# A change to a kernel

A Trainium2 kernel in Tile. Each change is traced through the code before it is run; then its result is given, and at the end why.

## The inputs

From the reference program:

~~~python
D_MODEL = 1024
BATCH = 1
SEQ = 256
DEPTH = 2
A_HEADS = 8
A_KV_HEADS = 2
A_HEAD_DIM = 64
A_WIDTH = A_HEADS * A_HEAD_DIM
IDX_HEADS = 8
IDX_DIM = 32
TOPK_MAX = 256
Q_BLOCK = 128
ROPE_THETA = 500000.0
ROPE_FRACTION = 4
SC_WIDTH = 512
SC_CONV = 3
RW_HEADS = 8
RW_HEAD_DIM = 64
RW_WIDTH = RW_HEADS * RW_HEAD_DIM
RW_W_LORA = 64
RW_A_LORA = 64
RW_G_LORA = 128
RW_IN = 3 * RW_WIDTH + RW_W_LORA + RW_A_LORA + RW_G_LORA
RW_GN_EPS = 64e-5
N_BRANCH = 3
BRANCH_WIDTH = 512
D_FF = 2816
FFN_CONV = 3
RMS_EPS = 1e-6
POS_OFFSET_MAX = 4096
IN_SIZES = (A_WIDTH, A_KV_HEADS * A_HEAD_DIM, A_KV_HEADS * A_HEAD_DIM,
            IDX_HEADS * IDX_DIM, IDX_DIM, IDX_HEADS,
            SC_WIDTH, SC_WIDTH, SC_WIDTH,
            RW_IN,
            N_BRANCH * D_MODEL)
N_IN = sum(IN_SIZES)
HEAD_DIM = 64
A_HEADS_2 = 16
A_WIDTH_2 = A_HEADS_2 * HEAD_DIM
DILATED_PAIRS = ((128, 1), (512, 4), (2048, 16))
B_HEADS = D_MODEL // (2 * HEAD_DIM)
B_V_DIM = 2 * HEAD_DIM
def setup_inputs(seed=0):
    out = dict(first_inputs(seed))
    for name, value in second_inputs(seed + 1).items():
        if name != "x":
            out[name + "_2"] = value
    return out
def setup_inputs(seed=0):
    import zlib
    import numpy as np
    out = dict(_drawn_inputs(seed))
    spreads = {}
    factors = {'b_gate': 5.366,
     'rw_k_k': 6.414,
     'rw_ln_w': 4.995,
     'rw_ln_b': 3.936,
     'norm_w_2': 4.013,
     'lambda_k1_2': 3.194,
     'subln_w_2': 8.0}
    for name, (base, spread) in spreads.items():
        noise = np.random.default_rng([zlib.crc32(name.encode()), seed]).standard_normal(out[name].shape)
        drawn = base * np.exp(spread * noise) if base else spread * noise
        out[name] = jnp.asarray(drawn.astype(out[name].dtype))
    for name, factor in factors.items():
        out[name] = (out[name] * factor).astype(out[name].dtype)
    return out
~~~

## The kernel

This version passes the check below. Parts that the changes do not touch are left out, as marked.

~~~python
import math
from contextlib import ExitStack
import numpy as np
import concourse.bass as bass
import concourse.tile as tile
from concourse import mybir
from concourse._compat import with_exitstack
F32 = mybir.dt.float32
F32R = mybir.dt.float32r
I32 = mybir.dt.int32
AF = mybir.ActivationFunctionType
ALU = mybir.AluOpType
AX = mybir.AxisListType
PSUM = bass.MemoryType.PSUM
S = 256
D = 1024
BIG = 1e30
SPANS = ((0, 128), (128, 256))
TUNE = {"proj": 0.632, "prep": 1.053, "score": 1.103, "solve": 0.214, "chain": 1.032, "at": 0.746, "ix": 1.283, "at0": 38.317, "bulk0": 23.772, "a1": 5.404, "lag2": 0.0, "a2": 4.976, "b2": 5.244}
def paced(g, f):
    for v in g:
        yield v if callable(v) else v * f
THETA = np.float32(500000.0)
def _const_table():
    p = np.arange(128)
    t0, t1 = p[:, None], p[:, None] + 128
    s1, s2 = np.arange(128)[None, :], np.arange(256)[None, :]
    cols = {"ident": np.eye(128)}
    def both(f):
        return np.concatenate([f(t0, s1), f(t1, s2)], axis=1)
    def dilated(t, s):
        d = t - s
        c = (d <= 128).astype(np.float64) + (d % 4 == 0) + (d % 16 == 0)
        return np.where(d >= 0, -np.log(np.maximum(c, 1)) + np.where(c > 0, 0.0, BIG), BIG)
# ... lines 35 to 56 left out
    off, at = {}, 0
# ... lines 58 to 61 left out
CONST, COFF = _const_table()
_K = 0.703952253
RSQRT = (-2.38924456, -1.875 * _K, float(np.nextafter(np.float32(1.25 * _K ** 3), np.float32(1))), -0.375 * _K ** 5)
def interleave(*streams):
    live = [[t, g, None] for t, g in streams]
    now = 0.0
    while live:
        ready = [s for s in live if s[2] is None or s[2]()]
        s = min(ready, key=lambda s: s[0])
        if s[2] is not None:
# ... lines 72 to 82 left out
def interleave_gen(a, b):
    live = [a, b]
    while live:
        for g in list(live):
            try:
                yield next(g)
            except StopIteration:
                live.remove(g)
class Core:
    def __init__(self, ctx, tc, consts):
        self.tc, self.nc = tc, tc.nc
        nc = self.nc
        pool = lambda n, b, **k: ctx.enter_context(tc.tile_pool(name=n, bufs=b, **k))
# ... lines 96 to 101 left out
        self.at = pool("at", 2, space=PSUM)
# ... lines 103 to 105 left out
        self.ident = self.cp.tile([128, 128], F32, name="ident")
        nc.sync.dma_start(out=self.ident, in_=consts[:, 0:128])
        self.h = self.cp.tile([128, 2, D], F32, name="h")
        self.ones = self.cp.tile([128, 128], F32, name="ones")
        nc.gpsimd.memset(self.ones, 1.0)
    def tables(self):
        c = self.cp.tile([128, CONST.shape[1] - 128], F32, name="consts")
        self.nc.sync.dma_start(out=c, in_=self.consts[:, 128:])
        self.c = {k: c[:, a - 128:a - 128 + n] for k, (a, n) in COFF.items() if a}
    def slot(self, *shape, dt=F32, name="s", extra=False):
        n = int(np.prod(shape))
        v = (self.sx if extra else self.sl).tile([128, 1024], dt, tag="s4", name=name)[:, :n]
        if len(shape) == 2:
            return v.rearrange("p (a b) -> p a b", a=shape[0])
        if len(shape) == 3:
            return v.rearrange("p (a b c) -> p a b c", a=shape[0], b=shape[1])
        return v
    def temp(self, *shape, name="t"):
        n = int(np.prod(shape))
        v = self.tp.tile([128, 512], F32, tag="t2", name=name)[:, :n]
        return v.rearrange("p (a b) -> p a b", a=shape[0]) if len(shape) == 2 else v
    def bank(self, pool, *shape, name="ps"):
        n = int(np.prod(shape))
        v = pool.tile([128, 512], F32, tag=pool.name if hasattr(pool, "name") else "b", name=name)[:, :n]
        if len(shape) == 2:
            return v.rearrange("p (a b) -> p a b", a=shape[0])
        return v
    def weights(self, src, kts, cols, by_cols):
        nc = self.nc
        raw = self.wp.tile([128, 2048], F32, tag="raw", name="raw", bufs=2)
        r3 = raw[:, :kts * cols].rearrange("p (k c) -> p k c", k=kts)
        nc.sync.dma_start(out=r3, in_=src.rearrange("(k p) c -> p k c", p=128))
        parts = []
        if by_cols:
            halves = [(slice(0, kts), slice(a, a + cols // 2)) for a in (0, cols // 2)]
        else:
            m = kts if kts * cols <= 1024 else (kts + 1) // 2
            halves = [(slice(a, min(a + m, kts)), slice(0, cols)) for a in range(0, kts, m)]
        for ks, cs in halves:
            v = r3[:, ks, cs]
            k, c = v.shape[1], v.shape[2]
            hi = self.wp.tile([128, 1024], F32R, tag="whi", name="whi", bufs=3)[:, :k * c].rearrange("p (k c) -> p k c", k=k)
            lo = self.wp.tile([128, 1024], F32R, tag="wlo", name="wlo", bufs=3)[:, :k * c].rearrange("p (k c) -> p k c", k=k)
# ... lines 149 to 152 left out
    def operand(self, pairs):
        out = []
        for _ in range(pairs):
            v = self.slot(2, 2, S, dt=F32R, name="op")
            out.append((v[:, 0], v[:, 1]))
        return out
    def split(self, x, hi, lo):
        self.nc.scalar.activation(out=hi, in_=x, func=AF.Copy)
        self.nc.vector.tensor_tensor(out=lo, in0=x, in1=hi.bitcast(F32), op=ALU.subtract)
    def block(self, ps, hi, lo, x, ks, nk):
        for k in ks:
            xh, xl = x[k // 2]
            xh, xl = xh[:, k % 2], xl[:, k % 2]
            self.nc.tensor.matmul(ps, lhsT=hi[:, k], rhs=xh, start=k == 0, stop=False)
            self.nc.tensor.matmul(ps, lhsT=hi[:, k], rhs=xl, start=False, stop=False)
            self.nc.tensor.matmul(ps, lhsT=lo[:, k], rhs=xh, start=False, stop=k == nk - 1)
    def feature_pair(self, src, c0, x, nk, pool=None, between=(), ready=None):
        ps = self.bank(pool or self.mm, 2, S)
        calls = list(between)
        parts = ready or self.weights(src[:, c0:c0 + 256], nk, 256, nk > 4)
        for b in range(2):
            hi, lo = parts[b] if nk > 4 else (v[:, :, 128 * b:128 * b + 128] for v in parts[0])
            self.block(ps[:, b], hi, lo, x, range(nk), nk)
            if calls:
                calls.pop(0)()
        return ps
    def token_major(self, src, c0, n, x, nk, ready=None, between=(), first=0, tiles=False):
        calls = list(between)
        ps = [self.bank(self.mm, 512) for _ in range(2)]
        begins = list(range(first, nk, 4)) + list(range(0, first, 4))
        last = begins[-1] + min(4, nk - begins[-1]) - 1
        for k0 in begins:
            k1 = min(nk, k0 + 4)
            k = k0
            parts = ready if ready and k0 == 0 else self.weights(src[128 * k0:128 * k1, c0:c0 + n], k1 - k0, n, False)
            todo = []
            for hi, lo in parts:
                m = hi.shape[1]
                for t in range(2):
                    for i in range(m):
                        todo.append((t, k + i, hi[:, i], lo[:, i], i == m - 1 and t == 1))
                k += m
            if tiles and k0 == begins[-1]:
                todo.sort(key=lambda v: v[0])
            for t, kk, hi, lo, end in todo:
                xh, xl = (v[:, kk % 2, 128 * t:128 * t + 128] for v in x[kk // 2])
                self.nc.tensor.matmul(ps[t][:, :n], lhsT=xh, rhs=hi, start=kk == first, stop=False)
                self.nc.tensor.matmul(ps[t][:, :n], lhsT=xh, rhs=lo, start=False, stop=False)
                self.nc.tensor.matmul(ps[t][:, :n], lhsT=xl, rhs=hi, start=False, stop=kk == last)
                call = calls.pop(0) if end and calls else None
                if call:
                    call()
        return ps
    def rsqrt(self, x, scale=1.0):
        v = self.nc.vector
        p, n = x.shape
        y = self.sp.tile([128, 16], F32, tag="rsy", name="rsy", bufs=2)[:p, :n]
        a = self.sp.tile([128, 16], F32, tag="rsa", name="rsa", bufs=2)[:p, :n]
        b = self.sp.tile([128, 16], F32, tag="rsb", name="rsb", bufs=2)[:p, :n]
# ... lines 212 to 223 left out
    def rstd(self, ss, n, eps):
        self.nc.vector.tensor_scalar(out=ss, in0=ss, scalar1=1.0 / n, scalar2=eps, op0=ALU.mult, op1=ALU.add)
        self.rsqrt(ss)
        return ss
    def gains(self, w):
        nc = self.nc
        one = lambda v: v.rearrange("(r p) -> r p", p=128)
        two = lambda v: v.rearrange("l (r p) -> (l r) p", p=128)
        g = self.cp.tile([128, 66], F32, name="gains")
        def load(eng, *srcs):
            rows = self.temp(128, name="rows")
            n = 0
            for v in srcs:
                eng.dma_start(out=rows[n:n + v.shape[0]], in_=v)
                n += v.shape[0]
            return rows[0:n]
        def place(rows, a):
            n = rows.shape[0]
            ps = self.bank(self.at, n)
            nc.tensor.transpose(ps, rows, self.ident[0:n, 0:n])
            nc.vector.tensor_copy(g[:, a:a + n], ps)
        place(load(nc.scalar, two(w["norm_mix"])), 0)
# ... lines 246 to 255 left out
        yield
    def squares(self, c, src=None, out=None, ts=(0, 1)):
        for t in ts:
            x = self.h[:, t, 512 * c:512 * c + 512] if src is None else src[t][:, 512 * c:512 * c + 512]
            self.nc.scalar.activation(out=self.temp(512, name="sq"), in_=x, func=AF.Square,
                                      accum_out=(self.ss if out is None else out)[:, c, t:t + 1])
    def sums(self, name="ss"):
        return self.sp.tile([128, 2, 2], F32, tag=name, name=name)
# ... lines 264 to 267 left out
        both = self.slot(2, 2, S, name="xt")
# ... lines 269 to 279 left out
    def norm_scale(self, eps, ss=None, ts=slice(0, 2)):
        ss = self.ss if ss is None else ss
        r = self.sp.tile([128, 2], F32, tag="nr", name="nr", bufs=4)[:, ts]
        self.nc.vector.scalar_tensor_tensor(out=r, in0=ss[:, 0, ts], scalar=D * eps, in1=ss[:, 1, ts], op0=ALU.add, op1=ALU.add)
        self.rsqrt(r, D ** 0.5)
        return r
    def rows_of(self, r):
        nc = self.nc
        d = self.temp(2, 128, name="diag")
        ps = self.bank(self.at, S)
        for t in range(2):
            nc.vector.tensor_scalar(out=d[:, t], in0=self.ident, scalar1=r[:, t:t + 1], scalar2=None, op0=ALU.mult)
            nc.tensor.matmul(ps[:, 128 * t:128 * t + 128], lhsT=self.ones, rhs=d[:, t], start=True, stop=True)
        rb = self.temp(S, name="rb")
        nc.scalar.copy(rb, ps)
        return rb
    def normalise(self, rb, x):
        def pair(j):
            self.nc.vector.tensor_tensor(out=self.xt[j], in0=self.xt[j], in1=rb.unsqueeze(1).to_broadcast([128, 2, S]), op=ALU.mult)
            self.split(self.xt[j], *x[j])
        return [lambda j=j: pair(j) for j in range(4)]
    def last_half(self, w):
        def after(c):
            self.raw_half(self.g["both"], c)
            if c == 0:
                self.gb, self.sg, self.hg = self.row_gains(w["norm_final"]), self.sums("sg"), [self.slot(D, name="hg") for _ in range(2)]
            for t in range(2):
                q = slice(512 * c, 512 * c + 512)
                self.nc.vector.tensor_tensor(out=self.hg[t][:, q], in0=self.h[:, t, q], in1=self.gb[:, q], op=ALU.mult)
            self.squares(c, self.hg, self.sg)
        return after
    def row_gains(self, g):
        gb = self.slot(D, name="gb")
        self.nc.scalar.dma_start(out=gb, in_=g.partition_broadcast(128))
        return gb
    def flip_pair(self, src, j):
        ps = self.bank(self.at, 2, S)
        for a in range(2):
            for t in range(2):
                k = 2 * j + a
                self.nc.tensor.transpose(ps[:, a, 128 * t:128 * t + 128], src[t][:, 128 * k:128 * k + 128], self.ident)
        return ps
    def residual(self, src, x, nk, after, first=0, between=()):
        for c in range(0, D, 512):
            ps = self.token_major(src, c, 512, x, nk, None, () if c else between, first)
            for t in range(2):
                self.nc.vector.tensor_tensor(out=self.h[:, t, c:c + 512], in0=ps[t], in1=self.h[:, t, c:c + 512], op=ALU.add)
            after(c // 512)
    def finish(self, src, x, nk, g, out):
        nc = self.nc
        gb, hg = self.row_gains(g), [self.slot(D, name="hg") for _ in range(2)]
        self.ss = self.sums()
        for c in range(2):
            ps = self.token_major(src, 512 * c, 512, x, nk, tiles=c == 1)
            q = slice(512 * c, 512 * c + 512)
            for t in range(2):
                nc.vector.tensor_tensor(out=self.h[:, t, q], in0=ps[t], in1=self.h[:, t, q], op=ALU.add)
                self.squares(c, ts=(t,))
                nc.vector.tensor_tensor(out=hg[t][:, q], in0=self.h[:, t, q], in1=gb[:, q], op=ALU.mult)
                if c:
                    r = self.norm_scale(1e-6, ts=slice(t, t + 1))
                    nc.vector.tensor_scalar(out=hg[t][:, 0:512], in0=hg[t][:, 0:512], scalar1=r, scalar2=None, op0=ALU.mult)
                    nc.scalar.activation(out=hg[t][:, 512:D], in_=hg[t][:, 512:D], func=AF.Copy, scale=r)
                    for e, d in ((nc.sync, slice(0, 512)), (nc.scalar, slice(512, D))):
                        e.dma_start(out=out[128 * t:128 * t + 128, d], in_=hg[t][:, d])
    def rope(self, q, cc, ss):
        nc = self.nc
        rot, n = cc.shape[1], q.shape[1]
        half = rot // 2
        tmp = self.sp.tile([128, n, rot], F32, tag=f"rope{rot}", name="rope", bufs=1)
        b = lambda v: v.unsqueeze(1).to_broadcast([128, n, v.shape[1]])
        nc.vector.tensor_tensor(out=tmp[:, :, 0:half], in0=q[:, :, half:rot], in1=b(ss[:, 0:half]), op=ALU.mult)
        nc.vector.tensor_tensor(out=tmp[:, :, half:rot], in0=q[:, :, 0:half], in1=b(ss[:, half:rot]), op=ALU.mult)
        nc.vector.tensor_tensor(out=q[:, :, 0:rot], in0=q[:, :, 0:rot], in1=b(cc), op=ALU.mult)
        nc.vector.tensor_tensor(out=q[:, :, 0:rot], in0=q[:, :, 0:rot], in1=tmp, op=ALU.add)
    def softmax_pair(self, qt, kt, mask, pool):
        nc = self.nc
        ps = [self.bank(pool, 384) for _ in range(2)]
        z = self.sp.tile([128, 4], F32, tag="z", name="z", bufs=3)
        for t, (a, n) in enumerate(SPANS):
            for b in range(2):
                r = slice(64 * b, 64 * b + 64)
                nc.tensor.matmul(ps[b][:, a:a + n], lhsT=qt[r, 128 * t:128 * t + 128], rhs=kt[r, 0:n], start=True, stop=True)
        out = []
        for b in range(2):
            e = self.sp.tile([128, 384], F32, tag="e", name="e", bufs=4)
            m = self.sp.tile([128, 2], F32, tag="m", name="m", bufs=4)
# ... lines 367 to 374 left out
        return out
    def scale_rows(self, e, z, act=False):
        for t, (a, n) in enumerate(SPANS):
            if act:
                self.nc.scalar.activation(out=e[:, a:a + n], in_=e[:, a:a + n], func=AF.Copy, scale=z[:, t:t + 1])
                continue
            self.nc.vector.tensor_scalar(out=e[:, a:a + n], in0=e[:, a:a + n], scalar1=z[:, t:t + 1], scalar2=None, op0=ALU.mult)
    def pipelined(self, heads, step):
        n = len(heads)
        state = {}
        for i in range(n + 2):
            if i < n:
                state[i] = heads[i][0]()
                yield step / 3
            if 0 <= i - 2 < n:
                heads[i - 2][2](state.pop(i - 2))
                yield step / 3
            if 0 <= i - 1 < n:
                state[i - 1] = heads[i - 1][1](state[i - 1])
                yield step / 3
    def flip_probs(self, p):
        ps = self.bank(self.at, 384)
        for j in range(3):
            self.nc.tensor.transpose(ps[:, 128 * j:128 * j + 128], p[:, 128 * j:128 * j + 128], self.ident)
        pt = self.sp.tile([128, 384], F32, tag="pt", name="pt", bufs=3)
        self.nc.scalar.copy(pt, ps)
        return pt
    def apply_pair(self, out, pts, vs):
        nc = self.nc
        half = lambda b: slice(64 * b, 64 * b + 64)
        for b in range(2):
            nc.tensor.matmul(out[half(b)], lhsT=vs[b][0], rhs=pts[b][:, 0:256], start=True, stop=False)
        for b in range(2):
            nc.tensor.matmul(out[half(b), 128:256], lhsT=vs[b][1], rhs=pts[b][:, 256:384], start=False, stop=True)
class Block1:
    def __init__(self, k, w):
        self.k, self.w = k, w
        self.idx_scale = (8 ** -0.5) * (32 ** -0.5)
        self.sd = [k.cp.tile([128, 4, 128], F32, name=f"sd{i}") for i in range(2)]
        for s in self.sd:
            k.nc.gpsimd.memset(s, 0.0)
    def rope_tables(self):
        k, nc = self.k, self.k.nc
        pi = k.cp.tile([128, 2], I32, name="posi")
        nc.sync.dma_start(out=pi, in_=self.w["positions"][0].rearrange("(t p) -> p t", p=128), allow_slow_non_contiguous=True)
        pf = k.cp.tile([128, 2], F32, name="posf")
# ... lines 421 to 446 left out
        cs = k.cp.tile([128, 2, 2 * n], F32, name="cossin")
# ... lines 448 to 452 left out
    def vectors(self, l):
        k, nc, w = self.k, self.k.nc, self.w
        one = lambda v: v.rearrange("(r p) -> r p", p=128)
        two = lambda v: v.rearrange("j (r p) -> (j r) p", p=128)
# ... lines 457 to 461 left out
        for g in groups:
            rows = k.temp(128, name="rows")
            n = 0
            for name, src, m in g:
                nc.gpsimd.dma_start(out=rows[n:n + m], in_=src)
                n += m
            loads.append((rows, n, g))
        yield
        vec = k.sp.tile([128, 204], F32, tag="vec", name="vec", bufs=2)
        c0 = 0
        for rows, n, g in loads:
            ps = k.bank(k.at, 128)
            nc.tensor.transpose(ps[:, :n], rows[:n], k.ident[:n, :n])
            nc.vector.tensor_copy(vec[:, c0:c0 + n], ps[:, :n])
            c = c0
# ... lines 477 to 479 left out
            if c0 == 0:
                der = k.sp.tile([128, 52], F32, tag="der", name="der", bufs=2)
                for name, src, a, b, s, o in (("hb_gate", "b_gate", 0, 24, 0.5, 0.0), ("1-mu", "mu", 24, 38, -1.0, 1.0),
                                              ("hw0", "w0", 38, 42, 0.5, 0.0), ("ha0", "a0", 42, 46, 0.5, 0.0),
                                              ("1-k_a", "k_a", 46, 50, -1.0, 1.0)):
                    nc.vector.tensor_scalar(out=der[:, a:b], in0=out[src], scalar1=s, scalar2=o, op0=ALU.mult, op1=ALU.add)
                    out[name] = der[:, a:b]
            c0 += n
# ... lines 488 to 490 left out
    def first_heads(self, l, ready=None):
# ... lines 492 to 494 left out
        ps = k.token_major(w_in, 0, 384, k.xu, 8, ready)
        r = k.norm_scale(1e-6)
        rq = k.sp.tile([128, 2], F32, tag="rq", name="rq")
# ... lines 498 to 501 left out
        ps = k.token_major(w_in, 384, 384, k.xu, 8, None, k.normalise(k.rows_of(r), self.x))
        self.av = v = k.sp.tile([128, 2, 128], F32, tag="av", name="av", bufs=1)
# ... lines 504 to 507 left out
    def attn_project(self, l):
# ... lines 509 to 511 left out
        ix = [k.sp.tile([128, 296], F32, tag=f"ix{t}", name="ix", bufs=1) for t in range(2)]
        ps = k.token_major(w_in, 768, 296, self.x, 8)
# ... lines 514 to 516 left out
        for t in range(2):
            k.rope(qk[t].rearrange("p (h d) -> p h d", d=64), self.cc16[:, t], self.ss16[:, t])
            k.rope(ix[t][:, 0:288].rearrange("p (h d) -> p h d", d=32), self.cc8[:, t], self.ss8[:, t])
        self.ix = ix
        yield 8.0
    def indexer(self):
        k, nc = self.k, self.k.nc
        ix = self.ix
        ki4 = k.temp(2, 128, name="ki4")
        for t in range(2):
            nc.vector.tensor_copy(ki4[:, t].rearrange("p (a d) -> p a d", a=4), ix[t][:, 256:288].unsqueeze(1).to_broadcast([128, 4, 32]))
        kz = k.slot(4, S, name="kz")
        nc.gpsimd.memset(kz, 0.0)
        ps = k.bank(k.at, S)
        for t in range(2):
            nc.tensor.transpose(ps[:, 128 * t:128 * t + 128], ki4[:, t], k.ident)
        for a in range(4):
            nc.scalar.copy(kz[32 * a:32 * a + 32, a], ps[32 * a:32 * a + 32])
        ps = k.flip_pair([ix[0][:, 0:256], ix[1][:, 0:256]], 0)
        qt = k.temp(2, S, name="qiT")
        nc.scalar.copy(qt, ps)
        work = k.sp.tile([128, 384], F32, tag="isc", name="isc", bufs=1)
        for t, (c, n) in enumerate(SPANS):
            for hh in range(4):
                ps = k.bank(k.at, 2, n)
                nc.tensor.matmul(ps, lhsT=qt[:, hh // 2, 128 * t:128 * t + 128], rhs=kz[:, 2 * (hh % 2):2 * (hh % 2) + 2, 0:n],
                                 start=True, stop=True)
                rel = k.temp(2, n, name="rel")
                nc.scalar.activation(out=rel, in_=ps, func=AF.Relu)
                yield n / 128.0
                for b in range(2):
                    h = 2 * hh + b
                    first = h == 0
                    nc.vector.scalar_tensor_tensor(out=work[:, c:c + n], in0=rel[:, b], scalar=ix[t][:, 288 + h:289 + h],
                                                   in1=k.c["causal"][:, c:c + n] if first else work[:, c:c + n],
                                                   op0=ALU.mult, op1=ALU.subtract if first else ALU.add)
            best = k.sp.tile([128, 8], F32, tag="best", name="best")
# ... lines 554 to 557 left out
        mask = k.sp.tile([128, 384], F32, tag="mask", name="mask", bufs=1)
# ... lines 559 to 573 left out
        ps = k.flip_pair([kd[:, 0], kd[:, 1]], 0)
# ... lines 575 to 580 left out
            def probs(ezs):
                for ez in ezs:
                    k.scale_rows(*ez, True)
                return [k.flip_probs(e) for e, _ in ezs]
            def out(pts):
                if a == 0:
                    banks[j] = k.bank(k.pv, 2, S)
                k.apply_pair(banks[j][:, a], pts, [(v[:, 0, 64 * j:64 * j + 64], v[:, 1, 64 * j:64 * j + 64])] * 2)
                if a:
                    k.split(banks[j], *ya[j])
            return lambda: k.softmax_pair(qt[:, i], kt[:, j], mask, k.at), probs, out
        yield from k.pipelined([pair(i) for i in range(4)], 2 * TUNE["a1"])
        self.ya = ya
    def conv(self, out, x, taps, src_psum=True):
        nc = self.k.nc
        nc.scalar.activation(out=out, in_=x, func=AF.Copy, scale=taps[2])
        nc.vector.scalar_tensor_tensor(out=out[:, 1:S], in0=x[:, 0:S - 1], scalar=taps[1], in1=out[:, 1:S], op0=ALU.mult, op1=ALU.add)
        nc.vector.scalar_tensor_tensor(out=out[:, 2:S], in0=x[:, 0:S - 2], scalar=taps[0], in1=out[:, 2:S], op0=ALU.mult, op1=ALU.add)
# ... lines 599 to 619 left out
    def rw_project(self, l):
# ... lines 621 to 623 left out
        vp = self.rp.tile([128, 4, 64 + S], F32, name="vp")
        nc.gpsimd.memset(vp[:, :, 0:64], 0.0)
        lo = k.temp(2, S, name="lora")
        for j in (6, 2, 3, 0, 1, 4, 5):
            ps = k.feature_pair(w_in, 2600 + 256 * j, self.x, 8)
            for a in range(2):
                b = 2 * j + a
                z = r[:, b] if b < 4 else kx[:, b - 4] if b < 8 else vp[:, b - 8, 64:] if b < 12 else lo[:, b - 12]
                nc.scalar.activation(out=z, in_=ps[:, a], func=AF.Copy, scale=v["1-mu"][:, b:b + 1])
                nc.vector.scalar_tensor_tensor(out=z[:, 1:S], in0=ps[:, a, 0:S - 1], scalar=v["mu"][:, b:b + 1], in1=z[:, 1:S],
                                               op0=ALU.mult, op1=ALU.add)
            yield 5.2
        self.r, self.kx, self.vp, self.lo = r, kx, vp, lo
    def rw_prepare(self, l):
        k, nc, v, w = self.k, self.k.nc, self.v, self.w
# ... lines 639 to 650 left out
        two = ((sig, 0, "hw0"), (a, 64, "ha0"))
# ... lines 652 to 672 left out
        E = k.slot(4, S, name="E")
# ... lines 674 to 680 left out
        self.pc = k.sp.tile([128, 4, 4], F32, tag="pc", name="pc", bufs=1)
# ... lines 682 to 684 left out
        ps = k.bank(k.rk, 2, 8)
# ... lines 686 to 690 left out
        rt = k.sp.tile([128, 2, 8], F32, tag="rt", name="rt", bufs=1)
        nc.vector.tensor_scalar(out=rt, in0=ps, scalar1=1e-24, scalar2=None, op0=ALU.max)
        k.rsqrt(rt.rearrange("p a b -> p (a b)"))
        ps = k.bank(k.rk, S)
        for t in range(2):
            nc.tensor.transpose(ps[0:8, 128 * t:128 * t + 128], rt[:, t], k.ident)
        rs = k.sp.tile([8, S], F32, tag="rs", name="rs", bufs=1)
        nc.vector.tensor_copy(rs, ps[0:8])
# ... lines 699 to 704 left out
        yield 6.0
        ar = [k.slot(2, 4, 128, name="ar") for _ in range(2)]
        bk = [k.slot(2, 4, 128, name="bk") for _ in range(2)]
        half = lambda x, j: x[:, 2 * j:2 * j + 2].rearrange("p b t -> p (b t)").rearrange("p (c t) -> p c t", t=64)
        out = lambda x, j, s: x[j].rearrange("p b c t -> p (b c) t")[:, :, 64 * s:64 * s + 64]
        for j in range(2):
            nc.vector.scalar_tensor_tensor(out=out(ar, j, 0), in0=half(kn, j), scalar=-1.0, in1=half(sig, j), op0=ALU.mult, op1=ALU.mult)
            nc.vector.tensor_tensor(out=out(ar, j, 1), in0=half(r, j), in1=half(P, j), op=ALU.mult)
            nc.vector.tensor_tensor(out=half(kn, j), in0=half(kn, j), in1=half(a, j), op=ALU.mult)
            nc.vector.tensor_tensor(out=out(bk, j, 0), in0=half(kn, j), in1=half(iP, j), op=ALU.mult)
            for b in (2 * j, 2 * j + 1):
                nc.vector.tensor_scalar(out=a[:, b], in0=a[:, b], scalar1=v["k_a"][:, b:b + 1], scalar2=v["1-k_a"][:, b:b + 1],
                                        op0=ALU.mult, op1=ALU.add)
            nc.vector.tensor_tensor(out=half(a, j), in0=half(a, j), in1=half(kx, j), op=ALU.mult)
            nc.vector.tensor_tensor(out=out(bk, j, 1), in0=half(a, j), in1=half(iP, j), op=ALU.mult)
            for b in (2 * j, 2 * j + 1):
                nc.vector.scalar_tensor_tensor(out=kx[:, b], in0=r[:, b], scalar=v["r_k"][:, b:b + 1], in1=a[:, b], op0=ALU.mult, op1=ALU.mult)
            yield 7.0
        self.bonus = k.sp.tile([128, 2, 8], F32, tag="bonus", name="bonus", bufs=1)
        ps = k.bank(k.rk, 2, 8)
# ... lines 725 to 727 left out
        nc.vector.tensor_copy(self.bonus, ps)
        self.ar, self.bk = ar, bk
    def rw_scores(self):
        k, nc = self.k, self.k.nc
        ar, bk = self.ar, self.bk
        self.gmf = self.rp.tile([128, 32, 128], F32, name="gm")
        gm = [self.gmf[:, 8 * c:8 * c + 8] for c in range(4)]
        mask = k.c["gmask"].unsqueeze(1).to_broadcast([128, 4, 128])
        for c in range(4):
            ps = [k.bank(k.rk, 4, 128) for _ in range(2)]
            for hh in range(4):
                for p in range(2):
                    s = slice(64 * p, 64 * p + 64)
                    nc.tensor.matmul(ps[p][:, hh], lhsT=bk[hh // 2][s, hh % 2, c], rhs=ar[hh // 2][s, hh % 2, c], start=True, stop=True)
            for p in range(2):
                nc.vector.tensor_tensor(out=gm[c][:, 4 * p:4 * p + 4], in0=ps[p], in1=mask, op=ALU.mult)
            yield 2.5
        self.gm = gm
    def rw_tokens(self):
        k, nc, bk = self.k, self.k.nc, self.bk
        bkt, uv = [k.slot(2, 512, name="bkt") for _ in range(2)], [k.slot(2, 512, name="uv") for _ in range(2)]
        vt = k.slot(2, 512, name="vt")
        for c in range(4):
            ps = k.bank(k.rk, 4, 128)
            for b in range(4):
                nc.tensor.transpose(ps[:, b], bk[b // 2][:, b % 2, c], k.ident)
            nc.scalar.copy(bkt[c // 2][:, c % 2], ps.rearrange("p a b -> p (a b)"))
            ps = k.bank(k.rk, 4, 128)
            for b in range(4):
                nc.tensor.transpose(ps[:, b], self.vp[:, b, 64 * c:64 * c + 128], k.ident)
            nc.scalar.copy(uv[c // 2][64:128, c % 2], ps[64:128].rearrange("p a b -> p (a b)"))
            if c % 2:
                nc.scalar.copy(vt[:, c // 2], ps.rearrange("p a b -> p (a b)"))
            yield 1.5
        self.bkt, self.uv, self.vt = bkt, uv, vt
        self.rw_rows()
    def rw_solve(self):
        k, nc = self.k, self.k.nc
        gm = self.gm
        lb, tt, pr = k.slot(32, 32, name="lb"), k.slot(32, 32, name="tt"), k.slot(1024, name="pr")
        for i in range(2):
            q = slice(32 * i, 32 * i + 32)
            nc.vector.transpose(out=lb[q], in_=self.gmf[q, :, q].rearrange("p b t -> p t b"))
        nc.gpsimd.memset(lb[0:64].rearrange("p a b -> p (a b)")[:, 0:1024:33], 1.0)
        nc.scalar.copy(lb[64:128], lb[0:64])
        nc.gpsimd.memset(tt[:, 0:16], 0.0)
        for i in range(2):
            q = slice(64 * i, 64 * i + 64)
            nc.gpsimd.memset(tt[q, 0:16].rearrange("p a b -> p (a b)")[:, i:512:34], 1.0)
        for t in range(1, 32):
# ... lines 778 to 786 left out
        ti = self.rp.tile([64, 32, 64], F32, name="ti")
        nc.gpsimd.memset(ti, 0.0)
        for i in range(2):
            q = slice(32 * i, 32 * i + 32)
            nc.vector.transpose(out=ti[q, :, q].rearrange("p b t -> p t b"), in_=tt[q].rearrange("p j t -> p t j"))
        t1 = k.slot(32, 32, name="t1")
        nc.vector.transpose(out=t1[0:32], in_=tt[0:32])
        xs = k.slot(32, 32, name="xs")
        for h in range(2):
            ps = k.bank(k.rk, 16, 32)
            for b in range(16):
                bb = 16 * h + b
                nc.tensor.matmul(ps[32:64, b], lhsT=gm[bb // 8][0:32, bb % 8, 32:64], rhs=t1[0:32, :, bb], start=True, stop=True)
            nc.scalar.copy(xs[32:64, 16 * h:16 * h + 16], ps[32:64])
        for h in range(2):
            ps = k.bank(k.rk, 16, 32)
            for b in range(16):
                nc.tensor.matmul(ps[0:32, b], lhsT=xs[32:64, 16 * h + b], rhs=ti[32:64, 16 * h + b, 32:64], start=True, stop=True)
            nc.scalar.copy(ti[0:32, 16 * h:16 * h + 16, 32:64], ps[0:32])
        self.ti = ti
        yield 4.0
    def rw_chain(self):
        k, nc = self.k, self.k.nc
        ar, gm, bkt, uv, ti = self.ar, self.gm, self.bkt, self.uv, self.ti
        for c in range(4):
            s_old, s_new = self.sd[c % 2], self.sd[(c + 1) % 2]
            u2 = uv[c // 2][:, c % 2]
            ps = k.bank(k.rk, 8, 64)
            for hh in range(4):
                if c:
                    nc.tensor.matmul(ps[0:64, 2 * hh:2 * hh + 2], lhsT=ar[hh // 2][:, hh % 2, c, 0:64], rhs=s_old[:, hh], start=True, stop=False)
                for p in range(2):
                    h = 2 * hh + p
                    nc.tensor.matmul(ps[0:64, h], lhsT=gm[c][64:128, 4 * p + hh, 0:64], rhs=u2[64:128, 64 * h:64 * h + 64], start=c == 0, stop=c == 0 or p == 1)
            wsb = k.temp(8, 64, name="wsb")
            nc.vector.tensor_copy(wsb[0:64], ps[0:64])
            ps = k.bank(k.rk, 8, 64)
            for h in range(8):
                b = 8 * c + 4 * (h % 2) + h // 2
                nc.tensor.matmul(ps[0:64, h], lhsT=ti[:, b], rhs=wsb[0:64, h], start=True, stop=True)
            nc.vector.tensor_copy(u2[0:64], ps[0:64].rearrange("p a b -> p (a b)"))
            if c < 3:
                ps = k.bank(k.rk, 4, 128)
                for hh in range(4):
                    nc.tensor.matmul(ps[:, hh], lhsT=bkt[c // 2][:, c % 2, 128 * hh:128 * hh + 128], rhs=u2[:, 128 * hh:128 * hh + 128], start=True, stop=True)
                for p in range(2):
                    q = slice(64 * p, 64 * p + 64)
                    pc = self.pc[q, :, c:c + 1].to_broadcast([64, 4, 64])
                    if c:
                        nc.vector.tensor_tensor(out=s_new[q, :, q], in0=ps[q, :, q], in1=s_old[q, :, q], op=ALU.add)
                        nc.vector.tensor_tensor(out=s_new[q, :, q], in0=s_new[q, :, q], in1=pc, op=ALU.mult)
                    else:
                        nc.vector.tensor_tensor(out=s_new[q, :, q], in0=ps[q, :, q], in1=pc, op=ALU.mult)
            y = k.bank(k.rk, 8, 64)
            o = slice(64 * (c % 2), 64 * (c % 2) + 64)
            for hh in range(4):
                if c:
                    nc.tensor.matmul(y[o, 2 * hh:2 * hh + 2], lhsT=ar[hh // 2][:, hh % 2, c, 64:128], rhs=s_old[:, hh], start=True, stop=False)
                for p in range(2):
                    h = 2 * hh + p
                    nc.tensor.matmul(y[o, h], lhsT=gm[c][:, 4 * p + hh, 64:128], rhs=u2[:, 64 * h:64 * h + 64], start=c == 0, stop=c == 0 or p == 1)
            if c == 0:
                self.yc = k.slot(2, 512, name="yc")
# ... lines 850 to 872 left out
    def rw_finish(self, t):
        k, nc = self.k, self.k.nc
        m = k.sp.tile([128, 16], F32, tag="gn", name="gn")
# ... lines 876 to 888 left out
    def gate(self, l, g, j, th):
        k, nc = self.k, self.k.nc
        ps = k.feature_pair(self.w["w_in"][l], 4392 + 1024 * g + 256 * j, self.x, 8)
        for a in range(2):
            b = 8 * g + 2 * j + a
            nc.scalar.activation(out=th[:, a], in_=ps[:, a], func=AF.Tanh, scale=0.5, bias=self.v["hb_gate"][:, b:b + 1])
    def branch(self, l, g, j, th, y, m):
        k, nc = self.k, self.k.nc
        ps = k.feature_pair(self.w["w_branch"][l, g], 256 * j, y, 4)
        if m is None:
            nc.vector.scalar_tensor_tensor(out=th, in0=th, scalar=1.0, in1=ps, op0=ALU.add, op1=ALU.mult)
        else:
            u = k.temp(2, S, name="up")
            nc.vector.scalar_tensor_tensor(out=u, in0=th, scalar=1.0, in1=ps, op0=ALU.add, op1=ALU.mult)
            nc.gpsimd.tensor_tensor(out=m, in0=m, in1=u, op=ALU.add)
        return th
    def rwkv(self, l):
        yield from paced(self.rw_project(l), TUNE["proj"])
        yield from paced(self.rw_prepare(l), TUNE["prep"])
        yield from paced(self.rw_scores(), TUNE["score"])
        yield from interleave_gen(self.rw_solve(), self.rw_tokens())
        yield from paced(self.rw_chain(), TUNE["chain"])
        self.rwkv_done = True
    def attend(self, l):
        if l == 0:
            self.rope_tables()
        yield from self.attn_project(l)
        yield from paced(self.indexer(), TUNE["ix"])
        yield from self.attention()
        self.attend_done = True
# ... lines 919 to 947 left out
    def mix(self, l):
        k, nc = self.k, self.k.nc
        with k.tc.tile_pool(name=f"rw{l}", bufs=1) as self.rp:
            self.l = l
            if l:
                self.first_heads(l)
            self.v = self.next_v
            self.rwkv_done = self.attend_done = False
            interleave((0.0, self.rwkv(l)), (TUNE["at0"], paced(self.attend(l), TUNE["at"])), (TUNE["bulk0"], self.bulk(l)))
        k.residual(self.w["w_out"][l], self.mg, 8, lambda c: k.raw_half(k.g["norm_ffn", l], c))
    def first_glu(self, l, r):
        k, nc = self.k, self.k.nc
        src = self.w["ffn_up"][l]
        banks = [k.bank(k.mm, S), k.bank(k.mm, S), k.bank(k.mm, S), k.bank(k.pv, S)]
        parts = [p for i in range(2) for p in k.weights(src[:, 2816 * i:2816 * i + 256], 8, 256, True)]
        for kk, bs in ((range(0, 4), range(3)), (range(4, 8), range(3)), (range(8), (3,))):
            for b in bs:
# ... lines 965 to 971 left out
        for i in range(2):
            ps = k.feature_pair(src, 2816 * i + 256, k.xu, 8, k.rk, steps[2 * i:2 * i + 2])
            nc.vector.tensor_tensor(out=z[1][:, i], in0=ps, in1=rb.unsqueeze(1).to_broadcast([128, 2, S]), op=ALU.mult)
        return z
    def ffn(self, l, after):
        with self.k.tc.tile_pool(name=f"ff{l}", bufs=3) as self.k.sx:
            self.ffn_body(l, after)
# ... lines 979 to 984 left out
        def shift(j, i, x):
            if i == 0:
                cu[j] = k.slot(2, 2, S, name="glu", extra=True)
            for a in range(2):
                b = 22 * i + 2 * j + a
                self.conv(cu[j][:, i, a], x[:, a], [taps[:, 44 * q + b:44 * q + b + 1] for q in range(3)])
        def finish(j):
            c = cu.pop(j)
            th = k.temp(2, S, name="fth")
            nc.scalar.activation(out=th, in_=c[:, 0], func=AF.Tanh, scale=0.5)
            nc.vector.scalar_tensor_tensor(out=th, in0=th, scalar=1.0, in1=c[:, 0], op0=ALU.add, op1=ALU.mult)
            nc.vector.scalar_tensor_tensor(out=th, in0=c[:, 1], scalar=0.5, in1=th, op0=ALU.mult, op1=ALU.mult)
            o = k.operand(1)
            k.split(th, *o[0])
            hid[j] = o[0]
# ... lines 1000 to 1018 left out
class Block2:
    def __init__(self, k, w):
        self.k, self.w = k, w
        self.lam_init = [0.8 - 0.6 * math.exp(-0.3 * l) for l in range(2)]
    def lam(self, l):
# ... lines 1024 to 1027 left out
        s = k.sp.tile([128, 2], F32, tag="lam2", name="lam2")
# ... lines 1029 to 1032 left out
        r = k.sp.tile([128, 1], F32, tag="lam3", name="lam3")
# ... lines 1034 to 1036 left out
    def heads(self, l, c0, scale, r=None, between=()):
        k, nc = self.k, self.k.nc
        ps = k.token_major(self.w["w_in_2"][l], c0, 512, self.x if r is None else k.xu, 8, None, self.pending(between))
        q = k.slot(2, 512, name="qtok", extra=True)
        cc, ss = (k.c[n].rearrange("p (t d) -> p t d", t=2) for n in ("cc", "ss"))
        if r is not None:
            rq = k.sp.tile([128, 2], F32, tag="rq", name="rq")
# ... lines 1044 to 1050 left out
    def pending(self, flips=()):
        flips, todo = list(flips), [None] + self.todo
        self.todo = []
        def both(*fs):
            for f in fs:
                if f:
                    f()
        n = max(len(flips), len(todo))
        return [lambda fs=tuple(v[i] for v in (todo, flips) if i < len(v)): both(*fs) for i in range(n)]
    def values(self, l, c0, r=None, between=()):
        k, nc = self.k, self.k.nc
        ps = k.token_major(self.w["w_in_2"][l], c0, 512, self.x if r is None else k.xu, 8, None, self.pending(between))
        v = k.slot(2, 512, name="v", extra=True)
        for t in range(2):
            if r is None:
                nc.scalar.copy(v[:, t], ps[t])
            else:
                nc.scalar.activation(out=v[:, t], in_=ps[t], func=AF.Copy, scale=r[:, t:t + 1])
        return v
    def gate(self, l, c0, g):
        k, nc = self.k, self.k.nc
        ps = k.feature_pair(self.w["w_in_2"][l], c0, self.x, 8)
        nc.scalar.activation(out=g, in_=ps, func=AF.Tanh, scale=0.5)
        nc.vector.scalar_tensor_tensor(out=g, in0=g, scalar=1.0, in1=ps, op0=ALU.add, op1=ALU.mult)
        return g
    def layer(self, l, after):
        with self.k.tc.tile_pool(name=f"at{l}", bufs=7) as self.k.sx:
            self.layer_body(l, after)
    def layer_body(self, l, after):
        k, nc, w = self.k, self.k.nc, self.w
        first, self.todo = {}, []
        def scale():
            r = k.norm_scale(1e-6)
            if l == 0:
# ... lines 1085 to 1089 left out
                rr = k.sp.tile([128, 2], F32, tag="rr", name="rr")
# ... lines 1091 to 1099 left out
        def rows():
            steps.extend(k.normalise(k.rows_of(first["u"]), self.x))
# ... lines 1102 to 1112 left out
    def bulk(self, l):
        k, nc, w = self.k, self.k.nc, self.w
        first, w_in = self.first, w["w_in_2"][l]
        def group(name, half, c0):
            a = first is not None and name == "a" and half == 0
            q = first["q"] if a else self.heads(l, c0 + 512 * half, -0.125)
            if not a:
                yield 10.4
            kt = first["k"] if a else self.heads(l, c0 + D + 512 * half, 1.0)
            if not a:
                yield 10.4
            v = first["v"] if a and l == 0 else self.values(l, c0 + 2 * D + 512 * half)
            if not (a and l == 0):
                yield 10.4
            self.sets[name, half] = q, kt, v
        def gates(name, c0):
            ts = [k.slot(2, 2, S, name="silu") for _ in range(2)]
            for j in range(4):
                self.silu[name, j] = self.gate(l, c0 + 256 * j, ts[j // 2][:, j % 2])
                yield 5.2
# ... lines 1133 to 1139 left out
        for i in range(2):
            ts = [k.slot(2, 2, S, name="gate") for _ in range(2)]
            for j in range(4):
# ... lines 1143 to 1145 left out
                yield 5.2
        for i, src, y, name in ((0, w["w_proj_a_2"][l], self.ya, "a"), (1, w["w_proj_b_2"][l], self.yb, "b")):
            yield lambda: name in self.done
            for j in range(4):
                ps = k.feature_pair(src, 256 * j, y, 8)
                m = ms[i, j]
                nc.vector.scalar_tensor_tensor(out=m, in0=m, scalar=1.0, in1=ps, op0=ALU.add, op1=ALU.mult)
# ... lines 1153 to 1158 left out
    def halved(self, m, hi, lo):
        nc = self.k.nc
        nc.scalar.activation(out=hi, in_=m, func=AF.Copy, scale=0.5)
        nc.vector.scalar_tensor_tensor(out=lo, in0=m, scalar=0.5, in1=hi.bitcast(F32), op0=ALU.mult, op1=ALU.subtract)
    def attend(self, l):
# ... lines 1164 to 1171 left out
                def probs(ezs):
                    for ez in ezs:
                        k.scale_rows(*ez)
                    return [k.flip_probs(e) for e, _ in ezs]
                def out(pts):
                    if a == 0:
                        banks[j] = k.bank(k.pv, 2, S)
                    k.apply_pair(banks[j][:, a], pts, [[v[:, t, 64 * h:64 * h + 64] for t in range(2)] for h in (2 * i, 2 * i + 1)])
                    if a:
                        self.pre["a", jj] = y = k.temp(2, S, name="ypre")
                        nc.scalar.copy(y, banks[j])
# ... lines 1183 to 1192 left out
        sw = k.sp.tile([128, 1], F32, tag="sw", name="sw")
        nc.vector.tensor_scalar(out=sw, in0=k.subln[l], scalar1=0.5 * (1.0 - self.lam_init[l]), scalar2=None, op0=ALU.mult)
        for half in range(2):
# ... lines 1196 to 1198 left out
            ss = k.sp.tile([128, 8], F32, tag="oss", name="oss")
            def head(i):
                def scores():
                    return k.softmax_pair(qt[:, i], kt[:, i], k.c["causal"], k.rk)
                def probs(es):
                    (e1, z1), (e2, z2) = es
                    nc.vector.tensor_scalar(out=z2, in0=z2, scalar1=nlam, scalar2=None, op0=ALU.mult)
                    k.scale_rows(e1, z1)
                    for t, (c, n) in enumerate(SPANS):
                        nc.vector.scalar_tensor_tensor(out=e1[:, c:c + n], in0=e2[:, c:c + n], scalar=z2[:, t:t + 1], in1=e1[:, c:c + n],
                                                       op0=ALU.mult, op1=ALU.add)
                    return k.flip_probs(e1)
                def out(at):
                    ps = k.bank(k.pv, 2, 128)
                    c = slice(128 * i, 128 * i + 128)
                    nc.tensor.matmul(ps[:, 0], lhsT=at[:, 0:128], rhs=v[:, 0, c], start=True, stop=True)
                    nc.tensor.matmul(ps[:, 1], lhsT=at[:, 128:256], rhs=v[:, 0, c], start=True, stop=False)
                    nc.tensor.matmul(ps[:, 1], lhsT=at[:, 256:384], rhs=v[:, 1, c], start=False, stop=True)
                    nc.scalar.copy(o[:, :, c], ps)
                    sq = k.temp(128, name="sq")
                    for t in range(2):
                        nc.scalar.activation(out=sq, in_=ps[:, t], func=AF.Square, accum_out=ss[:, 2 * i + t:2 * i + t + 1])
# ... lines 1221 to 1256 left out
def hybrid_two_blocks_kernel(ctx: ExitStack, tc: tile.TileContext, w: dict, consts: bass.AP, out: bass.AP):
    nc = tc.nc
    k = Core(ctx, tc, consts)
    b1, b2 = begin(k, w), Block2(k, w)
    b1.mix(0)
    b1.ffn(0, lambda c: k.raw_half(k.g["norm_mix", 1], c))
    b1.mix(1)
    b1.ffn(1, k.last_half(w))
    b2.layer(0, lambda src, x: k.residual(src, x, 8, lambda c: k.raw_half(k.g["norm_w_2", 1], c)))
    b2.layer(1, lambda src, x: k.finish(src, x, 8, w["final_norm_w_2"], out[0]))
_INS = ['x', 'positions', 'norm_mix', 'w_in', 'b_gate', 'sc_conv', 'rw_mu', 'rw_w0', 'rw_w_up', 'rw_a0', 'rw_a_up',
# ... lines 1268 to 1270 left out
def kernel(**inputs):
# ... lines 1272 to 1275 left out
    for name in _INS:
        a = np.ascontiguousarray(inputs[name])
        arrays[f"in_{name}_dram"] = a
        w[name] = nc.dram_tensor(f"in_{name}_dram", a.shape, mybir.dt.from_np(a.dtype), kind="ExternalInput").ap()
    arrays["consts_dram"] = CONST
    consts = nc.dram_tensor("consts_dram", CONST.shape, F32, kind="ExternalInput").ap()
    out = nc.dram_tensor("out_0_dram", (1, S, D), F32, kind="ExternalOutput").ap()
# ... lines 1283 to 1287 left out
~~~

## The check

Each version is built for the chip and then run in the instruction-level simulator with its race detector on. The run must end, and the outputs must be finite and agree with the reference within bounds. A version can fail by a data race, a semaphore race, a deadlock, NaN or inf, wrong values, a read of memory that it has not written, or a refusal by the build. The simulator fills memory that was never written with NaN and refuses most reads of bytes that still belong to an earlier tile. Tile gives a tile its slot at its first write; tiles of one tag take their slots in the order in which the code first writes them, while other ready work may be reordered; a deadlock over slots is found when the kernel is built.

## Change 1, to the kernel above

~~~diff
--- before.py
+++ after.py
@@ -317,8 +317,11 @@
         for a in range(2):
             for t in range(2):
                 k = 2 * j + a
-                self.nc.tensor.transpose(ps[:, a, 128 * t:128 * t + 128], src[t][:, 128 * k:128 * k + 128], self.ident)
+                self.flip(ps[:, a, 128 * t:128 * t + 128], src[t][:, 128 * k:128 * k + 128])
         return ps
+    def flip(self, out, x):
+        for r in (slice(0, 64), slice(64, 128)):
+            self.nc.tensor.transpose(out[:, r], x[r], self.ident[r, r])
     def residual(self, src, x, nk, after, first=0, between=()):
         for c in range(0, D, 512):
             ps = self.token_major(src, c, 512, x, nk, None, () if c else between, first)
@@ -395,7 +398,7 @@
     def flip_probs(self, p):
         ps = self.bank(self.at, 384)
         for j in range(3):
-            self.nc.tensor.transpose(ps[:, 128 * j:128 * j + 128], p[:, 128 * j:128 * j + 128], self.ident)
+            self.flip(ps[:, 128 * j:128 * j + 128], p[:, 128 * j:128 * j + 128])
         pt = self.sp.tile([128, 384], F32, tag="pt", name="pt", bufs=3)
         self.nc.scalar.copy(pt, ps)
         return pt
@@ -529,7 +532,7 @@
         nc.gpsimd.memset(kz, 0.0)
         ps = k.bank(k.at, S)
         for t in range(2):
-            nc.tensor.transpose(ps[:, 128 * t:128 * t + 128], ki4[:, t], k.ident)
+            k.flip(ps[:, 128 * t:128 * t + 128], ki4[:, t])
         for a in range(4):
             nc.scalar.copy(kz[32 * a:32 * a + 32, a], ps[32 * a:32 * a + 32])
         ps = k.flip_pair([ix[0][:, 0:256], ix[1][:, 0:256]], 0)
@@ -750,11 +753,11 @@
         for c in range(4):
             ps = k.bank(k.rk, 4, 128)
             for b in range(4):
-                nc.tensor.transpose(ps[:, b], bk[b // 2][:, b % 2, c], k.ident)
+                k.flip(ps[:, b], bk[b // 2][:, b % 2, c])
             nc.scalar.copy(bkt[c // 2][:, c % 2], ps.rearrange("p a b -> p (a b)"))
             ps = k.bank(k.rk, 4, 128)
             for b in range(4):
-                nc.tensor.transpose(ps[:, b], self.vp[:, b, 64 * c:64 * c + 128], k.ident)
+                k.flip(ps[:, b], self.vp[:, b, 64 * c:64 * c + 128])
             nc.scalar.copy(uv[c // 2][64:128, c % 2], ps[64:128].rearrange("p a b -> p (a b)"))
             if c % 2:
                 nc.scalar.copy(vt[:, c // 2], ps.rearrange("p a b -> p (a b)"))
~~~

### Trace

1. The diff, hunk by hunk:
 - `flip_pair` now calls `self.flip(...)` per 128 x 128 block, writing an `at` bank viewed as (2, 256).
 - New method `flip(out, x)`: two `nc.tensor.transpose` calls, with r = 0:64 and 64:128. Each reads `x[r]` and `self.ident[r, r]` and writes `out[:, r]`.
 - `flip_probs`: three blocks of a 384-column `at` bank, via `self.flip`.
 - `indexer`: two blocks of a 256-column `at` bank, via `k.flip`.
 - `rw_tokens`: two groups of four blocks, each filling a 512-column `rk` bank, via `k.flip`.
 - No pool tag, tile shape or buffer count changes.

2. Shapes. The old call had in_ [128, 128], identity [128, 128] and out [128, 128]. Each new call has in_ [64, 128], identity [64, 64] and out [128, 64]. A transpose is `in.T @ identity`, so K = 64, M = 128, N = 64. For r = 0:64, columns 0..63 of `out` receive x rows 0..63 transposed. For r = 64:128, columns 64..127 receive rows 64..127. `ident[64:128, 64:128]` is a diagonal block of the eye matrix, hence itself an identity. The arithmetic is right.

3. Are the operands legal? `x[64:128]` starts at partition 64 and so does `ident[64:128, 64:128]`; 64 is an allowed row start. Output starts at PSUM partition 0. All are F32 and dense. `[rows[:n], ident[:n, :n]]` in `vectors` already uses the partial-K form. Legality closes.

4. Names. In `flip_pair` the local `k` is an integer, but the call goes through `self.flip`. In `indexer` and `rw_tokens`, `k` is the Core from `k, nc = self.k, self.k.nc` (or `k, nc, bk = ...`), so `k.flip` resolves. `ident` is loaded in `Core.__init__` by `nc.sync.dma_start(out=self.ident, in_=consts[:, 0:128])`, before any use.

5. Is every byte that gets copied out written? `flip_probs`, j = 0: columns 0..63 and 64..127; j = 1: 128..191 and 192..255; j = 2: 256..319 and 320..383. The copy reads 384 columns. `rw_tokens` b = 0..3 covers 0..511. `flip_pair`, a = 1, t = 1 covers the last 128 of 512. No unwritten column remains, on all 128 output partitions since M = 128.

6. Do the accumulate bits matter? A transpose that clears the bank's bits leaves data alone, and nothing accumulates in these banks before the copy. The second transpose cannot disturb the first one's data through the bits. Values are unaffected on that path.

7. What orders the two transposes inside one `flip`? First: K rows 0..63, so array rows 0..63. Second: K rows 64..127, so array rows 64..127. These are two row tiles of one 64-row tiling mode. Both write the same `at` or `rk` bank, in all four quadrants (M = 128). With disjoint rows the array may run them at once: the Trainium skill's TensorE page has matmuls in distinct row groups overlapping, with starts about 4 ns apart. In-order start and completion therefore does not keep their streams apart.

8. Is concurrent writing into one bank permitted? The skill's PSUM page says different row tiles may not access the same bank at the same time, that the ISA does not restrict this and software must synchronise, and that two such TensorE writes in one bank x quadrant raise the collision error. Disjoint columns of the bank do not help, since the bank is one RAM per partition. N = 64 is well above the four-column size at which the error was measured.

9. Does Tile add a wait? Both instructions are on TensorE, and between two of them only queue order is given; bank tracking serialises pairs of different engines. The diff adds no copy, wait or critical section between the two iterations of `for r in (...)`. Nothing closes it.

10. How do the neighbouring lines treat 64-row operands? `softmax_pair` takes `r = slice(64 * b, 64 * b + 64)` and writes `ps[b]`, with two banks for the two row tiles. `rw_scores` likewise writes `ps[p]` for `s = slice(64 * p, ...)`. The first `rw_chain` product uses rows 64:128 only, and its other term has K = 128. In `rw_solve` the bank filled from `gm[...][0:32]` sees rows 0..31 only, and the one filled from `xs[32:64]` sees rows 32..63 only. So the printed code never places two disjoint row tiles in one bank; the new method is the first to do so.

11. How often does it occur? Each `flip` makes the pair. In `rw_tokens`, c = 0: eight transposes alternate row 0, row 64 into one `rk` bank, then eight more into the next. c = 2 and c = 3 repeat this. In `flip_pair` eight alternate in one `at` bank, in `flip_probs` six, in `indexer` four. Consecutive blocks also alternate (64, then 0), giving more pairs. A slow weight load might separate some pairs in time, but no line orders them.

12. Remaining places. Slot rotation: the count of `bank` calls is unchanged, so release and reuse of `at` and `rk` slots are as before and no deadlock arises. The scalar and vector copies out depend on all writes to the tile through Tile's tracking. `raw_half` is partly left out, so whether it calls `flip_pair` first is not shown; `indexer` and `rw_tokens` are printed and sufficient.

13. Weighing. Shapes, values, coverage and slots hold. The one fault is two TensorE writes from row tiles 0 and 64 into the same bank and quadrants with nothing ordering them, present at every converted site. The forecast is that the race detector will report a PSUM bank conflict, before any value comparison.

Verdict before the run: it fails with a data race (chance of passing: 7 in 100).

### Result

The version failed with a data race.

~~~text
PsumBankConflict: PSUM bank conflict (core 0): PE WRITE(ps_101) and the earlier PE WRITE(ps_101) both use PSUM bank 4, partitions 0-31, and nothing orders them: the earlier instruction is PE instruction #2 and engine PE is only synchronized with PE instructions through #0. PSUM collision: two Tensor Engine matmuls from different row tiles (stationary operands at SBUF partitions 0 and 64, tiling mode 64x128) write the same PSUM bank quadrant (partitions 0-127 and 0-127) without ordering. The PE array runs different row tiles of one tiling mode concurrently; on trn2 this is NRT error 1004 (PSUM_COLLISION) at 4 or more fp32 columns per matmul and silently wrong sums at 1-2 columns.
Prior Instruction I-102 :  PE Matmult wait:S[DMAHW2_49]>=16 out=[dt.float32@ps_101_set:[[512, 128], [1, 64]]] in=[dt.float32@ident_82_set:[[128, 64], [1, 64]], dt.float32@h_84_set:[[2048, 64], [1, 128]]] start_tensor_calc=True stop_tensor_calc=True is_transpose=True tile_size=(64, 128) tile_position=(0, 0) 
Current Instruction I-103 :  PE Matmult out=[dt.float32@ps_101_set+64:[[512, 128], [1, 64]]] in=[dt.float32@ident_82_set+8256:[[128, 64], [1, 64]], dt.float32@h_84_set+131072:[[2048, 64], [1, 128]]] start_tensor_calc=True stop_tensor_calc=True is_transpose=True tile_size=(64, 128) tile_position=(64, 0) 
~~~

## Trying a fix

Steps 7 to 9 found this fault. I-102 and I-103 are the two calls of one `flip`, at tile_position (0, 0) and (64, 0), both writing ps_101 in bank 4. Cutting columns instead of rows inside `flip` mends every converted site and keeps each bank.

~~~diff
--- before.py
+++ after.py
@@ -322,5 +322,5 @@
     def flip(self, out, x):
         for r in (slice(0, 64), slice(64, 128)):
-            self.nc.tensor.transpose(out[:, r], x[r], self.ident[r, r])
+            self.nc.tensor.transpose(out[r], x[:, r], self.ident)
     def residual(self, src, x, nk, after, first=0, between=()):
         for c in range(0, D, 512):
~~~

Each half now has K = 128, M = 64, N = 128, so both use all array rows and differ only in column tile, writing partitions 0-63 and 64-127. `apply_pair` already writes one bank in that form. Coverage stays 128 x 128 per block, and no tile or slot count changes. The remaining risk is a transpose whose output starts at partition 64, which no printed line used; the `rt` transpose shows the narrow-M form. Chance of passing: 93 in 100.

The patched version was refused by the build.

~~~text
DOES NOT COMPILE: (Matmult: I-103)Source Kernel "kernel:"File "kernel.py",line 324 [INTERNAL_ERROR] [NCC_IBIR151] PSUM partition on transpose matrix multiplication outputs must be 0, got partition 64 instead!
[cut]
~~~

### A second try, on top of the first

The first fault is not reported again, and the build now stops at a limit that the first patch ran into. I-103 is an instruction in transpose mode, and NCC_IBIR151 asks such outputs to start at PSUM partition 0. The call `transpose(out[r], x[:, r], self.ident)` with r = 64:128 starts at 64; r = 0:64 starts at 0. The message is cut, but its first line is whole. A repair has to keep all 128 array rows in both halves and avoid transpose mode at partition 64. An ordinary matmul computes the same product: lhsT = x[:, r] and rhs = `self.ident` give x[:, r].T in out[r]. Returning to row halves with separate banks would need a second bank per call and new copies at every caller, some of them left out. Only `flip` issues such a transpose, so one line mends every converted site.

~~~diff
--- before.py
+++ after.py
@@ -322,5 +322,5 @@
     def flip(self, out, x):
         for r in (slice(0, 64), slice(64, 128)):
-            self.nc.tensor.transpose(out[r], x[:, r], self.ident)
+            self.nc.tensor.matmul(out[r], lhsT=x[:, r], rhs=self.ident, start=True, stop=True)
     def residual(self, src, x, nk, after, first=0, between=()):
         for c in range(0, D, 512):
~~~

`rw_chain` already issues F32 matmuls with K = 128 and M = 64 into `y[o]`, starting at partition 0 or 64, so the form should build. Both halves use all array rows, which closes the collision, and banks and slots are unchanged. The new risk is numeric: values pass through multiplications by 1 and sums with zeros, where a NaN would spread or rounding could upset the indexer's selection. Finite inputs make a spreading NaN unlikely. Chance of passing: 88 in 100.

The patched version passed the check.

The run confirms that the column cut builds, meets no bank conflict and stays within bounds; it was not run on a chip. The patch cures the fault and keeps two half-size calls at every site, but gives up the 64-row contraction and transpose mode. "A repair has to keep all 128 array rows" is too strong: separate banks for the row tiles would also remove the collision.

## Why change 1 failed

The rule comes from the message and the Trainium skill's PSUM page: different row tiles may not write one bank at once, software must order them, and separate columns do not help. Tile leaves two TensorE instructions in queue order only. Before the change, these lines made one K = 128 transpose per block, so no second row tile existed.

A chip would be harmed too: the page and the message give error 1004 at four or more fp32 columns, and there are 64 here. This version was not run on a chip.

The build gave a second rule, which the first patch broke: the output of a transpose-mode matmul must start at PSUM partition 0. An ordinary F32 matmul into a column tile is free of that rule, as the `y[o]` products of `rw_chain` already were.

The trace in hindsight. The forecast was right. Steps 7 to 9 decided it: row tiles 0 and 64, one bank, queue order only. For the check, the result settles the doubt in step 11 that "A slow weight load might separate some pairs": no order was credited. Step 12 left open an unseen caller of `flip_pair`; the reported pair reads `h` at PE instruction #2, ahead of the `indexer` and `rw_tokens` sites it leaned on, so the call is likely `flip_pair` on `k.h`. Step 11's counts of eight, six and four hold, but its list "c = 2 and c = 3 repeat this" leaves out c = 1, which does the same. The patched version keeps every one of those sites and passes, so sharing a bank between two half-size writes was not the fault in itself; their being different row tiles was. The last patch also leaves transpose mode and puts the two halves of a block on different partitions, but the first halves of successive blocks still share a bank and its quadrants, all from one row tile.

To carry over. When TensorE writes come from different row tiles of one tiling mode, as when a full-height transpose or matmul is split along its contraction rows, check that each tile writes its own PSUM bank (the message reports the conflict by bank and quadrant), or that something stronger than queue order separates them; disjoint columns do not. If the split is moved to column tiles instead, check that no transpose-mode output starts away from PSUM partition 0.
